# A change to a kernel

A Trainium2 kernel in Tile. Each change is traced through the code before it is run; then its result is given, and at the end why.

## The inputs

From the reference program:

~~~python
D_MODEL = 1024
BATCH = 1
SEQ = 1024
DEPTH = 1
CTX_LEN = 256
GRID_W = 64
N_HEADS = 8
QK_NOPE_DIM = 128
QK_ROPE_DIM = 64
V_HEAD_DIM = 128
Q_RANK = 384
KV_RANK = 256
ROPE_AXIS_DIM = QK_ROPE_DIM // 2
ROPE_BASE = 10000.0
Q_BLOCK = 128
S5_WIDTH = D_MODEL // 2
S5_GROUP = 16
S5_GROUPS = S5_WIDTH // S5_GROUP
S5_STATE = 64
S5_DT_MIN = 1e-3
S5_DT_MAX = 1e-1
PEER_HEADS = 8
PEER_N_KEYS = 128
PEER_EXPERTS = PEER_N_KEYS * PEER_N_KEYS
PEER_TOPK = 16
PEER_QUERY_DIM = 256
PEER_HALF = PEER_QUERY_DIM // 2
TOKEN_BLOCK = 128
IN_SPLIT_POINTS = (Q_RANK, Q_RANK + KV_RANK, Q_RANK + KV_RANK + QK_ROPE_DIM, Q_RANK + KV_RANK + QK_ROPE_DIM + S5_WIDTH, Q_RANK + KV_RANK + QK_ROPE_DIM + S5_WIDTH + D_MODEL)
IN_WIDTH = Q_RANK + KV_RANK + QK_ROPE_DIM + S5_WIDTH + 2 * D_MODEL
DEEPNORM_ALPHA = (2.0 * DEPTH) ** 0.25
DEEPNORM_BETA = (8.0 * DEPTH) ** -0.25
LN_EPS = 1e-6
N_MOD = 6
kernel_name = 'hybrid_mla_s5_peer_dit_block'
~~~

The reference program's inputs, by name, type and shape:

~~~text
x: float32 [1, 1024, 1024]
c: float32 [1, 1024]
ctx: float32 [1, 256, 1024]
c_ctx: float32 [1024]
w_mod: float32 [1, 1024, 6144]
b_mod: float32 [1, 6144]
w_in: float32 [1, 1024, 3264]
q_norm_g: float32 [1, 384]
kv_norm_g: float32 [1, 256]
w_uq: float32 [1, 384, 1536]
w_ukv: float32 [1, 256, 2048]
s5_a_re: float32 [1, 2, 32, 64]
s5_a_im: float32 [1, 2, 32, 64]
s5_log_dt: float32 [1, 2, 32]
s5_b_re: float32 [1, 2, 32, 64, 16]
s5_b_im: float32 [1, 2, 32, 64, 16]
s5_c_re: float32 [1, 2, 32, 16, 64]
s5_c_im: float32 [1, 2, 32, 16, 64]
s5_d: float32 [1, 512]
w_glu: float32 [1, 512, 2048]
w_out: float32 [1, 1024, 1024]
ln1_g: float32 [1, 1024]
ln1_b: float32 [1, 1024]
peer_wq: float32 [1, 1024, 2048]
peer_keys: float32 [1, 8, 2, 128, 128]
peer_u: float32 [1, 16384, 1024]
peer_v: float32 [1, 16384, 1024]
ln2_g: float32 [1, 1024]
ln2_b: float32 [1, 1024]
~~~

## The kernel

This version passes the check below. Parts that the changes do not touch are left out, as marked.

~~~python
import math
from contextlib import ExitStack
import concourse.bass as bass
import concourse.tile as tile
from concourse import mybir
from concourse._compat import with_exitstack
F32 = mybir.dt.float32
F32R = mybir.dt.float32r
I32 = mybir.dt.int32
U32 = mybir.dt.uint32
AF = mybir.ActivationFunctionType
ALU = mybir.AluOpType
AX = mybir.AxisListType
PSUM = bass.MemoryType.PSUM
MUL, ADD, SUB = ALU.mult, ALU.add, ALU.subtract
D = 1024
NL = 8
NT = 10
KEYS = 1280
EXPERTS = 16384
EPS = 1e-6
ALPHA = 2.0 ** 0.25
SCALE = 192.0 ** -0.5
GC1 = 0.044715
GC2 = math.sqrt(2.0 / math.pi)
MAGIC = 12582912.0
WBUFS = 4
NRES = 4
NEI = 3
RB = 7
SCB = (2, 2, 2, 2)
SC2 = (1, 1, 1, 1)
CAB = (1, 1, 1, 1)
OHB = (1, 1, 1, 1)
QHB = (2, 2, 1, 2)
H2B = 1
HMB = 3
GROUPS = ((0,), (1, 2), (3, 4, 5), (6, 7))
DENSE = (3, 4, 5)
VEC = (6, 7)
TSTEP = (4, 2, 1)
TPRE = (0, 0, 0)
CHUNK = 32
GTP = 2
STB = 2
FIRST = 0
GSTEP = 6
EB = 8
EBANK = "S"
PRIO = (0, 3000, 3000, 0)
PDENSE = 0
LEAD = (0, 64, 0, 128, 0)
@with_exitstack
def block_kernel(ctx: ExitStack, tc: tile.TileContext, a: dict, out: bass.AP, dbg=None, stop=None):
    nc = tc.nc
    V, S, PE, GP, SY = nc.vector, nc.scalar, nc.tensor, nc.gpsimd, nc.sync
    def dump(name, ap):
        if dbg and name in dbg:
            SY.dma_start(dbg[name], ap)
    def pool(name, bufs=1, side=None, space=None):
        kw = {"name": name, "bufs": bufs}
        if side:
            kw["side"] = side
        if space is not None:
            kw["space"] = space
        return tc.alloc_tile_pool(**kw)
    FI = (GP if FIRST else V).tensor_scalar
    flip = [0]
    def evac(o, i, scale=None):
        flip[0] ^= 1
        if flip[0]:
            if scale is None:
                S.copy(o, i)
            else:
                S.activation(o, i, func=AF.Copy, scale=scale)
        elif scale is None:
            V.tensor_copy(o, i)
        else:
            V.tensor_scalar(o, i, scale, None, op0=MUL)
    const = pool("const")
    eye = const.tile([128, 128], F32, tag="eye", name="eye")
    SY.dma_start(eye, a["eye"])
    iota = const.tile([128, 128], F32, tag="iota", name="iota")
    SY.dma_start(iota, a["iota"])
    cols = pool("cols", bufs=4)
    hm_d = tc.dram_tile([NT, 128, 8 * 128], F32, name="hm_d")
    k_d = tc.dram_tile([8, 128, KEYS], F32, name="k_d")
    v_d = tc.dram_tile([8, 128, NT, 128], F32, name="v_d")
    sg_d = tc.dram_tile([NL, 128, 4, 128], F32, name="sg_d")
    mod_d = tc.dram_tile([4, D], F32, name="mod_d")
    us_d = tc.dram_tile([4, 128, 8, 192], F32, name="us_d")
    kd_d = [tc.dram_tile([240, 64], F32, name="kd_d%d" % q) for q in range(8)]
    h1_d = tc.dram_tile([NL, 128, D], F32, name="h1_d")
    h2_d = tc.dram_tile([NL, 128, D], F32, name="h2_d")
    h2T_d = tc.dram_tile([NL, 128, D], F32, name="h2T_d")
    gT_d = tc.dram_tile([128 * len(DENSE) // CHUNK, 128, 128, CHUNK], F32, name="gT_d")
    def rstd_of(var, eps, mul=1.0, u="", P=None):
        n = list(var.shape)
        P = P or cols
        v = P.tile(n, F32, tag="rs_v" + u, name="rs_v")
        V.tensor_scalar(v, var, mul, eps, op0=MUL, op1=ADD)
        y = P.tile(n, F32, tag="rs_y" + u, name="rs_y")
        t = P.tile(n, F32, tag="rs_t" + u, name="rs_t")
        V.tensor_scalar(y.bitcast(I32), v.bitcast(I32), 1, None, op0=ALU.logical_shift_right)
        V.tensor_scalar(y.bitcast(I32), y.bitcast(I32), -1, 0x5F3759DF, op0=MUL, op1=ADD)
        for _ in range(3):
            if n[1] == 1:
                V.scalar_tensor_tensor(t, y, v, y, op0=MUL, op1=MUL)
            else:
                V.tensor_tensor(t, y, y, op=MUL)
                V.tensor_tensor(t, t, v, op=MUL)
            V.tensor_scalar(t, t, -0.5, 1.5, op0=MUL, op1=ADD)
            V.tensor_tensor(y, y, t, op=MUL)
        return y
    def normalize(xs, u="", P=None):
        n = len(xs)
        P = P or cols
        u += str(n) if n > 1 else ""
        mv = P.tile([128, n, 2], F32, tag="bn_a" + u, name="bn_a")
        for j, x in enumerate(xs):
            st = P.tile([128, 2, 6], F32, tag="bn_s" + u, name="bn_s")
            for i in range(2):
                V.bn_stats(st[:, i, :], x[:, i * 512:(i + 1) * 512])
            V.bn_aggr(mv[:, j, :], st)
        rstd = rstd_of(mv[:, :, 1], EPS, u=u, P=P)
        off = P.tile([128, n], F32, tag="off" + u, name="off")
        V.scalar_tensor_tensor(off, mv[:, :, 0], -1.0, rstd, op0=MUL, op1=MUL)
        for j, x in enumerate(xs):
            S.activation(x, x, func=AF.Identity, scale=rstd[:, j:j + 1], bias=off[:, j:j + 1])
    def transpose8(x, put, tag="tp"):
        for h in range(2):
            pt = bank(tag, "tp", (128, 4, 128))
            for j in range(4):
                k = 4 * h + j
                PE.transpose(pt[:, j, :], x[:, k * 128:(k + 1) * 128], eye)
            put(h, pt)
    kpe_h = const.tile([128, KEYS], F32R, tag="kpe_h", name="kpe_h")
    kpe_l = const.tile([64, KEYS], F32R, tag="kpe_l", name="kpe_l")
    sil = const.tile([128, 8, 2], F32, tag="sil", name="sil")
    qng = const.tile([128, 3], F32, tag="qng", name="qng")
    W = pool("W")
    last = [None]
    def wload(src, shape):
        t = W.tile([128, 2048], F32, tag="w", bufs=WBUFS, name="w")
        n = 1
        for d in shape[1:]:
            n *= d
        names = "abcd"[:len(shape) - 1]
        dims = {names[i]: shape[i + 1] for i in range(len(names))}
        flat = " ".join(names)
        v = t[:, 0:n] if len(shape) == 2 else t[:, 0:n].rearrange(f"p ({flat}) -> p {flat}", **dims)
        last[0] = SY.dma_start(v, src)
        return v
    s5 = pool("s5")
    pre = pool("pre", side="right")
    ckvT = pre.tile([128, 2, KEYS], F32, tag="ckvT", name="ckvT")
    psum = pool("psum", space=PSUM)
    def bank(tag, name, shape=(128, 512)):
        return psum.tile(list(shape), F32, tag=tag, bufs={"tp": 1, "S": 3}.get(tag, 2), name=name)
    def split(hi, lo, x):
        S.copy(hi, x)
        V.tensor_tensor(lo, x, hi.bitcast(F32), op=SUB)
    xt = []
    def load_x(i):
        x = wload((a["x"][2 * i - 2:2 * i] if i else a["ctx"]).rearrange("l p d -> p l d"), [128, 2, D])
        xt.extend([x[:, 0, :], x[:, 1, :]])
    ccT = pre.tile([128, 8, 2], F32, tag="ccT", name="ccT")
    SY.dma_start(ccT, a["ccT"])
    bcol = pre.tile([128, 16], F32, tag="bcol", name="bcol")
# ... lines 170 to 173 left out
    def c32(tag, p=None):
        return (p or s5).tile([128, 32], F32, tag=tag, name=tag)
    are, aim, ldt = c32("are"), c32("aim"), c32("ldt")
    bre = s5.tile([128, 32, 16], F32, tag="Er", name="bre")
    bim = s5.tile([128, 32, 16], F32, tag="Ei", name="bim")
    cre = s5.tile([128, 32, 16], F32, tag="cre", name="cre")
    cni = s5.tile([128, 32, 16], F32, tag="cni", name="cni")
    dsk = s5.tile([16, 32, 16], F32, tag="dsk", name="dsk")
    mrow = pre.tile([128, 512], F32, tag="kv", bufs=3, name="mrow")
    GP.memset(mrow, 0.0)
    pmr = bank("mm", "pmr")
    for k in range(8):
        wt = wload(a["w_mod_a"][k], [128, 2048])
        for j in range(4):
            PE.matmul(pmr[32 * j:32 * j + 2, :], sil[:, k, :], wt[:, j * 512:(j + 1) * 512],
                      start=(k == 0), stop=(k == 7), tile_position=(0, 32 * j))
    with tc.issue_after(last[0].ins if hasattr(last[0], 'ins') else last[0]):
        load_x(0)
        w1 = s5.tile([128, 8, 512], F32, tag="U", name="w1")
# ... lines 193 to 206 left out
    modc = pre.tile([128, 2, 8, 2], F32, tag="modc", name="modc")
# ... lines 208 to 212 left out
    def project(n):
# ... lines 214 to 221 left out
        hm = pre.tile([128, 8, 128], F32, tag="hm", bufs=HMB, name="hm")
        def put(h, pt, hm=hm, cond=cond):
            for j in range(4):
                k = 4 * h + j
                sc, sh = modc[:, 1, k, cond:cond + 1], modc[:, 0, k, cond:cond + 1]
                if j % 2:
                    S.activation(hm[:, k, :], pt[:, j, :], func=AF.Identity, scale=sc, bias=sh)
                else:
                    V.tensor_scalar(hm[:, k, :], pt[:, j, :], sc, sh, op0=MUL, op1=ADD)
        transpose8(x, put, "S")
        S.dma_start(hm_d[n], hm.rearrange("p a b -> p (a b)"))
        pc = bank("mm", "pc", (128, 4, 128))
        for b in range(4):
            for k in range(8):
                PE.matmul(pc[:, b, :], w1[:, k, b * 128:(b + 1) * 128], hm[:, k, :], start=(k == 0), stop=(k == 7))
        su = pre.tile([128, 4, 128], F32, tag="kv", bufs=3, name="su")
        S.copy(su, pc)
# ... lines 239 to 247 left out
    kf, kr, ki, pw2 = c32("kf"), c32("kr"), s5.tile([128, 32], I32, tag="ki", name="ki"), c32("pw2")
# ... lines 249 to 264 left out
    V.tensor_tensor(mag, are, dtt, op=MUL)
# ... lines 266 to 277 left out
    def cmul(o_r, o_i, xr, xi, yr, yi, ta, tb, eng=None):
        e = eng or V
        e.tensor_tensor(ta, xr, yr, op=MUL)
        e.tensor_tensor(tb, xi, yi, op=MUL)
        e.tensor_tensor(o_r, ta, tb, op=SUB)
        e.tensor_tensor(ta, xr, yi, op=MUL)
        e.tensor_tensor(tb, xi, yr, op=MUL)
        e.tensor_tensor(o_i, ta, tb, op=ADD)
# ... lines 286 to 290 left out
    def csquare(r, i):
        V.tensor_tensor(sq[0], r, r, op=MUL)
        V.tensor_tensor(sq[1], i, i, op=MUL)
        V.tensor_tensor(sq[2], r, i, op=MUL)
        V.tensor_tensor(r, sq[0], sq[1], op=SUB)
        V.tensor_tensor(i, sq[2], sq[2], op=ADD)
# ... lines 297 to 299 left out
    ulr = s5.tile([128, 8, 32], F32, tag="ulr", name="ulr")
    uli = s5.tile([128, 8, 32], F32, tag="uli", name="uli")
# ... lines 302 to 306 left out
    tb1 = s5.tile([128, 32, 16], F32, tag="Et", name="tb1")
    tb2 = s5.tile([128, 32, 16], F32, tag="Et8", name="tb2")
    ph0r = s5.tile([128, 32, 32], F32, tag="ph0r", name="ph0r")
    ph0i = s5.tile([128, 32, 32], F32, tag="ph0i", name="ph0i")
# ... lines 311 to 318 left out
    pwr = s5.tile([128, 9, 32], F32, tag="pwr", name="pwr")
    pwi = s5.tile([128, 9, 32], F32, tag="pwi", name="pwi")
# ... lines 321 to 328 left out
    V.tensor_tensor(den, are, are, op=MUL)
# ... lines 330 to 333 left out
    V.tensor_tensor(fr, am1, are, op=MUL)
# ... lines 335 to 341 left out
    bbr = s5.tile([128, 32, 16], F32, tag="bbr", name="bbr")
    bbi = s5.tile([128, 32, 16], F32, tag="bbi", name="bbi")
    tb3 = s5.tile([128, 32, 16], F32, tag="z", name="tb3")
    tb4 = s5.tile([128, 32, 16], F32, tag="yv", name="tb4")
    cmul(bbr, bbi, fr.unsqueeze(2).to_broadcast([128, 32, 16]), fi.unsqueeze(2).to_broadcast([128, 32, 16]),
         bre, bim, tb3, tb4)
    er = s5.tile([128, 32, 8], F32, tag="er", name="er")
    ei = s5.tile([128, 32, 8], F32, tag="ei", name="ei")
    rr = s5.tile([128, 32, 8], F32, tag="rr", name="rr")
    ri = s5.tile([128, 32, 8], F32, tag="ri", name="ri")
# ... lines 352 to 359 left out
    def s5_build(q):
# ... lines 361 to 363 left out
        Er = s5.tile(sh8, F32, tag="Er", name="Er")
        Ei = s5.tile(sh8, F32, tag="Ei", name="Ei")
        Et = s5.tile(sh8, F32, tag="Et", name="Et")
# ... lines 367 to 374 left out
        ks = s5.tile([128, 3, 64], F32, tag="ks", name="ks")
# ... lines 376 to 393 left out
        t["T"] = s5.tile([128, 8, 4, 16], F32, tag="T", bufs=2, name="T")
# ... lines 395 to 398 left out
        for i, E in ((0, Er), (1, Ei)):
# ... lines 400 to 402 left out
            m = s5.tile([128, 4, 128], F32, tag="Pm%d" % i, name="Pm")
            S.copy(m, pp)
            t["P"].append(m)
        Rr = s5.tile(sh8, F32, tag="Rr", bufs=2, name="Rr")
        Ri = s5.tile(sh8, F32, tag="Ri", bufs=2, name="Ri")
        Et8 = s5.tile(sh8, F32, tag="Et8", name="Et8")
# ... lines 409 to 417 left out
        phr = s5.tile([128, 4, 160], F32, tag="phr", bufs=2, name="phr")
        phi = s5.tile([128, 4, 160], F32, tag="phi", bufs=2, name="phi")
        p1t = s5.tile([128, 4, 64], F32, tag="p1t", name="p1t")
        p2t = s5.tile([128, 4, 64], F32, tag="p2t", name="p2t")
# ... lines 422 to 431 left out
        t["ph"] = phr, phi
        return t
    def s5_states(q, t):
        t["st"] = []
        for i in range(2):
            Pm = t["P"][i]
            st = s5.tile([128, 4, 160], F32, tag="st%d" % i, bufs=2, name="st")
            for h in range(2):
# ... lines 440 to 444 left out
                S.copy(st[:, 2 * h:2 * h + 2, :], pS)
            t["st"].append(st)
    def s5_out(q, t):
        g0 = 4 * q
# ... lines 449 to 451 left out
        w1t = s5.tile([128, 4, 160], F32, tag="w1t", name="w1t")
        w2t = s5.tile([128, 4, 160], F32, tag="w2t", name="w2t")
        dec = s5.tile([128, 4, 160], F32, tag="dec", name="dec")
        gr = s5.tile([128, 4, 160], F32, tag="gr", bufs=2, name="gr")
        gi = s5.tile([128, 4, 160], F32, tag="gi", bufs=2, name="gi")
# ... lines 457 to 475 left out
        yv = s5.tile([128, 8, 4, 16], F32, tag="yv", name="yv")
        pY = bank("acc", "pY", (128, 4, 8, 16))
        for g in range(4):
            PE.matmul(pY[:, g], U[:, g0 + g, 32:160], T[:, :, g, :], start=True, stop=False)
            PE.matmul(pY[:, g], Hr[:, g, :], Rm[0][:, g], start=False, stop=False)
            PE.matmul(pY[:, g], Hi[:, g, :], Rm[1][:, g], start=False, stop=True)
        S.copy(yv, pY.rearrange("p g l c -> p l g c"))
        if dbg and "y%d" % q in dbg:
            dump("y%d" % q, yv)
        yf = yv.rearrange("p l g c -> p (l g c)")
        z = s5.tile([128, 512], F32, tag="z", name="z")
# ... lines 487 to 490 left out
        V.scalar_tensor_tensor(z, z, 1.0, yf, op0=ADD, op1=MUL)
        lo = 64 * (q % 2)
        for h in range(2):
            pt = bank("acc", "ptg", (128, 4, 128))
            zt = s5.tile([64, 4, 128], F32, tag="zt", bufs=1, name="zt")
# ... lines 496 to 498 left out
            S.activation(zt, pt[0:64], func=AF.Copy, scale=0.5)
            S.dma_start(sg_d[4 * h:4 * h + 4, lo:lo + 64, q // 2, :].rearrange("l p c -> p l c"), zt)
    zero4 = s5.tile([128, 4, 1], F32, tag="zero4", name="zero4")
    GP.memset(zero4, 0.0)
    parts = [s5_build(0)]
    w1b = [wload(a["w_in1"][:, k:k + 4, 0:384], [128, 4, 384]) for k in (0, 4)]
    wk = [wload(a["w_ukv"][:, k, :], [128, 2048]) for k in range(2)]
    U = s5.tile([128, 32, 192], F32, tag="U", name="U")
    ul = us_d.rearrange("b (g c) l j -> l c (b g) j", c=16)
# ... lines 508 to 510 left out
    kng = pre.tile([128, 2], F32, tag="kng", name="kng")
    SY.dma_start(kng, a["kv_norm_g"])
    ropt = pre.tile([128, 8, 128], F32, tag="ropt", name="ropt")
    SY.dma_start(ropt, a["rope_tok"])
    def compress(n):
        lat = n - 2
        ctxt = lat < 0
        hm = pre.tile([128, 8, 128], F32, tag="hm", bufs=HMB, name="hm")
        SY.dma_start(hm.rearrange("p a b -> p (a b)"), hm_d[n])
        pb = bank("mm", "pb")
        w = 320 if ctxt else 384
        for k in range(8):
            PE.matmul(pb[:, 0:w], hm[:, k, :], w1b[k // 4][:, k % 4, 0:w], start=(k == 0), stop=(k == 7))
        junk = pre.tile([128, 256], F32, tag="junk", name="junk")
        ss = cols.tile([128, 1], F32, tag="ss", name="ss")
        S.activation(junk, pb[:, 0:256], func=AF.Square, accum_out=ss)
        rk = rstd_of(ss, EPS, 1.0 / 256)
        nrm = pre.tile([128, 384], F32, tag="nrm", bufs=2, name="nrm")
        S.activation(nrm[:, 0:256], pb[:, 0:256], func=AF.Copy, scale=rk)
        if ctxt:
            S.copy(nrm[:, 256:320], pb[:, 256:320])
            S.copy(nrm[:, 320:384], pb[:, 256:320])
        else:
            tmp = pre.tile([128, 128], F32, tag="ktmp", name="ktmp")
            V.tensor_tensor(tmp, pb[:, 256:384], ropt[:, lat, :], op=MUL)
            V.tensor_tensor(nrm[:, 256:320], tmp[:, 0:64], tmp[:, 64:128], op=ADD)
            S.copy(nrm[:, 320:384], nrm[:, 256:320])
# ... lines 538 to 545 left out
    def values(n):
        for h in range(2):
            ps = bank("mm", "pv")
            for k in range(2):
                PE.matmul(ps, ckvT[:, k, n * 128:(n + 1) * 128], wk[k][:, 1024 + h * 512:1536 + h * 512],
                          start=(k == 0), stop=(k == 1))
            vt = pre.tile([128, 512], F32, tag="kv", bufs=3, name="vt")
            S.copy(vt, ps)
            S.dma_start(v_d[4 * h:4 * h + 4, :, n, :].rearrange("h p d -> p h d"), vt.rearrange("p (h d) -> p h d", h=4))
    def keys(h, c0, c1):
        ps = bank("mm", "pk")
        for k in range(2):
            PE.matmul(ps[:, 0:c1 - c0], wk[k][:, h * 128:(h + 1) * 128], ckvT[:, k, c0:c1],
                      start=(k == 0), stop=(k == 1))
        kt = pre.tile([128, 512], F32, tag="kv", bufs=3, name="kt")
        S.copy(kt[:, 0:c1 - c0], ps[:, 0:c1 - c0])
        S.dma_start(k_d[h, :, c0:c1], kt[:, 0:c1 - c0])
    for n in range(NT):
        if n < 8:
            s5_states(n, parts[n])
        if n < 7:
            parts.append(s5_build(n + 1))
        if 0 < n < 9:
            s5_out(n - 1, parts[n - 1])
        compress(n)
        if n:
# ... lines 572 to 582 left out
    dump("KT", k_d)
    dump("sg", sg_d)
    s5.release()
    pre.release()
    def modulation_rows(M):
        rows = M.tile([128, 512], F32, tag="rows", name="rows")
        brow = M.tile([128, 512], F32, tag="brow", name="brow")
        for r in range(2):
# ... lines 591 to 593 left out
            for k in range(8):
                wt = wload(a["w_mod_b"][r, k], [128, 4, 512])
                for j in range(4):
                    PE.matmul(ps[32 * j:32 * j + 1, :], sil[:, k, 0:1], wt[:, j, :],
# ... lines 598 to 605 left out
    if stop == "pre":
# ... lines 607 to 609 left out
        const.release()
        return
    R = {}
    def open_retrieval():
        R["pp"] = pp = pool("pp", side="right")
        R["rows"] = pool("rows", bufs=RB, side="right")
        R["diag"] = [pp.tile([128, 4, 4, 32], F32, tag="diag%d" % i, name="diag") for i in range(2)]
        for d in R["diag"]:
            V.memset(d, 0.0)
    def fin(i, P):
        t = P.tile([128, D], F32, tag="fin", name="fin")
        SY.dma_start(t, (mod_d[3], a["ln2_g"], a["ln2_b"])[i].partition_broadcast(128))
        return t
    def attention(A, grp, att):
        nt = len(grp)
        ntok = 128 * nt
        cqT = A.tile([128, 3, ntok], F32, tag="cqT", name="cqT")
        rq = A.tile([128, 2, ntok], F32, tag="rq", name="rq")
        SY.dma_start(rq, a["rope_feat"][:, :, 128 * grp[0]:128 * grp[0] + ntok])
        C = pool("C")
        wcq = [wload(a["w_cq"][0:2].rearrange("j p a b -> p j a b"), [128, 2, 8, 128]), wload(a["w_cq"][2], [128, 8, 128])]
        wcq = [wcq[0][:, 0], wcq[0][:, 1], wcq[1]]
        for i, l in enumerate(grp):
            hmT = C.tile([128, 8, 128], F32, tag="hmc", bufs=2, name="hmc")
            SY.dma_start(hmT.rearrange("p a b -> p (a b)"), hm_d[l + 2])
            pa = bank("mm", "pa")
            for j in range(3):
                for k in range(8):
                    PE.matmul(pa[:, j * 128:(j + 1) * 128], hmT[:, k, :], wcq[j][:, k, :], start=(k == 0), stop=(k == 7))
            nq = C.tile([128, 384], F32, tag="nq", name="nq")
            ss = cols.tile([128, 1], F32, tag="ss", name="ss")
# ... lines 641 to 649 left out
        A = pool("A")
        late = []
        def finish(P, sm3, vt, i, h):
            rs = cols.tile([128, 1], F32, tag="smx", name="smx")
            V.tensor_reduce(rs, sm3, axis=AX.X, op=ADD)
            V.reciprocal(rs, rs)
            PT = A.tile([128, NT, 128], F32, tag="PT", name="PT")
            for b0, b1 in ((0, 4), (4, 8), (8, 10)):
                pt = bank("tp", "pt", (128, 4, 128))
                for j in range(b0, b1):
                    PE.transpose(pt[:, j - b0, :], P[:, j * 128:(j + 1) * 128], eye)
                S.copy(PT[:, b0:b1, :], pt[:, 0:b1 - b0, :])
            po = bank("mm", "po")
            for j in range(NT):
                PE.matmul(po[:, 0:128], PT[:, j, :], vt[:, j, :], start=(j == 0), stop=(j == NT - 1))
            S.activation(att[i][:, h * 128:(h + 1) * 128], po[:, 0:128], func=AF.Copy, scale=rs)
        for pr in range(4):
            qn = []
            qr = A.tile([128, ntok], F32, tag="qr", name="qr")
            rl = A.tile([128, ntok], F32R, tag="rl", name="rl")
            q2 = rl.bitcast(F32)
            wq = wload(a["w_uq"][pr], [128, 3, 512])
            for j in (2, 3, 0, 1):
                ps = bank("mm", "pq")
                for k in range(3):
                    PE.matmul(ps[:, 0:ntok], wq[:, k, j * 128:(j + 1) * 128], cqT[:, k, :], start=(k == 0), stop=(k == 2))
                if j < 2:
                    qh = A.tile([128, ntok], F32R, tag="qnh", bufs=2, name="qnh")
                    ql = A.tile([128, ntok], F32R, tag="qnl", bufs=2, name="qnl")
                    split(qh, ql, ps[:, 0:ntok])
                    qn.append((qh, ql))
                else:
                    V.tensor_tensor(qr if j == 2 else q2, ps[:, 0:ntok], rq[:, j - 2, :], op=MUL)
            V.tensor_tensor(qr, qr, q2, op=ADD)
            rh = A.tile([128, ntok], F32R, tag="rh", name="rh")
            split(rh, rl, qr)
            for hh in range(2):
                h = 2 * pr + hh
                lo = 64 * hh
                st = A.tile([128, ntok], F32R, tag="qst", bufs=2, name="qst")
                S.copy(st[0:64], rh[lo:lo + 64].bitcast(F32))
                V.tensor_copy(st[64:128], rl[lo:lo + 64].bitcast(F32))
                kt = wload(k_d[h], [128, KEYS])
                kc = []
                for c in range(3):
                    c0, w = 512 * c, (512 if c < 2 else 256)
                    kh = A.tile([128, w], F32R, tag="kh%d" % c, name="kh")
                    kl = A.tile([128, w], F32R, tag="kl%d" % c, name="kl")
                    split(kh, kl, kt[:, c0:c0 + w])
                    kc.append((kh, kl))
                vt = A.tile([128, NT, 128], F32, tag="vt", bufs=2, name="vh")
                SY.dma_start(vt, v_d[h])
                qh, ql = qn[hh]
                for i in range(nt):
                    ts = slice(i * 128, (i + 1) * 128)
                    mx = cols.tile([128, 3], F32, tag="mx", name="mx")
                    pS = []
                    for c in range(3):
                        c0, w = 512 * c, (512 if c < 2 else 256)
                        cs = slice(c0, c0 + w)
                        ps = bank("S", "pS")[:, 0:w]
                        kh, kl = kc[c]
                        PE.matmul(ps, qh[:, ts], kh, start=True, stop=False)
                        PE.matmul(ps, ql[:, ts], kh, start=False, stop=False)
                        PE.matmul(ps, qh[:, ts], kl, start=False, stop=False)
                        PE.matmul(ps, st[:, ts], kpe_h[:, cs], start=False, stop=False)
                        PE.matmul(ps, st[0:64, ts], kpe_l[:, cs], start=False, stop=True)
                        V.reduce_max(mx[:, c:c + 1], ps, axis=AX.X)
                        pS.append(ps)
                    mb = cols.tile([128, 1], F32, tag="mb", name="mb")
                    V.reduce_max(mb, mx, axis=AX.X)
                    V.tensor_scalar(mb, mb, -SCALE, None, op0=MUL)
                    P = A.tile([128, KEYS], F32, tag="P", bufs=2, name="P")
                    sm3 = cols.tile([128, 3], F32, tag="sm3", name="sm3")
                    for c in range(3):
                        c0, w = 512 * c, (512 if c < 2 else 256)
                        S.activation(P[:, c0:c0 + w], pS[c], func=AF.Exp, scale=SCALE, bias=mb,
                                     accum_out=sm3[:, c:c + 1])
                    late.append((P, sm3, vt, i, h))
                    if len(late) > 1:
                        finish(*late.pop(0))
                yield
        finish(*late.pop(0))
        A.release()
        if dbg and "att" in dbg:
            for i, l in enumerate(grp):
                SY.dma_start(dbg["att"][l], att[i])
    def gates(A, grp, att):
        nt = len(grp)
        hmT, sgT = [], []
        for i, l in enumerate(grp):
            hmT.append(A.tile([128, 8, 128], F32, tag="hmT%d" % i, name="hmT"))
            SY.dma_start(hmT[i].rearrange("p a b -> p (a b)"), hm_d[l + 2])
            sgT.append(A.tile([128, 4, 128], F32, tag="sgT%d" % i, name="sgT"))
            SY.dma_start(sgT[i].rearrange("p a b -> p (a b)"), sg_d[l].rearrange("p a b -> p (a b)"))
        for j in range(4):
            cs = slice(j * 256, (j + 1) * 256)
            wg = [wload(a["w_gm"][j], [128, 8, 256]), wload(a["w_gs"][j], [128, 8, 256])]
            w = wload(a["w_glu"][j], [128, 2, 4, 256])
            wg += [w[:, 0], w[:, 1]]
            for i in range(nt):
                pg = bank("mm", "pg")
                for o, w in ((0, wg[0]), (256, wg[1])):
                    for k in range(8):
                        PE.matmul(pg[:, o:o + 256], hmT[i][:, k, :], w[:, k, :], start=(k == 0), stop=(k == 7))
                tg = A.tile([128, 768], F32, tag="tg", name="tg")
                S.activation(tg[:, 0:512], pg, func=AF.Tanh, scale=0.5)
                pb = bank("mm", "pgl")
                for o, w in ((256, wg[3]), (0, wg[2])):
                    for k in range(4):
                        PE.matmul(pb[:, o:o + 256], sgT[i][:, k, :], w[:, k, :], start=(k == 0), stop=(k == 3))
                S.activation(tg[:, 512:768], pb[:, 256:512], func=AF.Tanh, scale=0.5)
                V.scalar_tensor_tensor(tg[:, 512:768], tg[:, 512:768], 1.0, pb[:, 0:256], op0=ADD, op1=MUL)
                V.scalar_tensor_tensor(tg[:, 512:768], tg[:, 256:512], 1.0, tg[:, 512:768], op0=ADD, op1=MUL)
                V.scalar_tensor_tensor(att[i][:, cs], tg[:, 0:256], 1.0, att[i][:, cs], op0=ADD, op1=MUL)
                V.scalar_tensor_tensor(att[i][:, cs], tg[:, 512:768], 0.5, att[i][:, cs], op0=MUL, op1=ADD)
                yield
    def close(B, H, grp, mT):
        nt = len(grp)
        def table(src):
            t = B.tile([128, D], F32, tag="tab", bufs=5, name="tab")
            SY.dma_start(t, src.partition_broadcast(128))
            return t
        xs = []
        for i, l in enumerate(grp):
            xs.append(B.tile([128, D], F32, tag="x%d" % i, name="xr"))
            SY.dma_start(xs[i], a["x"][l])
        ga = table(mod_d[0])
        ws = [wload(a["w_out"][j], [128, 8, 256]) for j in range(4)]
        tabs = [ga] + [table(t) for t in (a["ln1_g"], a["ln1_b"], mod_d[2], mod_d[1])]
        h2T = []
        C = pool("C", bufs=3)
        for i, l in enumerate(grp):
            x = xs[i]
            for j in range(4):
                cs = slice(j * 256, (j + 1) * 256)
                ps = bank("mm", "po")
                for k in range(8):
                    PE.matmul(ps[:, 0:256], mT[i][:, k, :], ws[j][:, k, :], start=(k == 0), stop=(k == 7))
                t = B.tile([128, 256], F32, tag="ot", bufs=2, name="ot")
                V.tensor_tensor(t, ps[:, 0:256], tabs[0][:, cs], op=MUL)
                V.scalar_tensor_tensor(x[:, cs], x[:, cs], ALPHA, t, op0=MUL, op1=ADD)
            normalize([x], P=C)
            V.tensor_tensor(x, x, tabs[1], op=MUL)
            V.tensor_tensor(x, x, tabs[2], op=ADD)
            S.dma_start(h1_d[l], x)
            h2T.append(H.tile([128, 8, 128], F32, tag="h2T%d" % i, name="h2T"))
            normalize([x], P=C)
            V.tensor_tensor(x, x, tabs[3], op=MUL)
            V.tensor_tensor(x, x, tabs[4], op=ADD)
            if l not in DENSE:
                S.dma_start(h2_d[l], x)
            def put(h, pt, i=i):
                evac(h2T[i][:, 4 * h:4 * h + 4, :], pt)
            transpose8(x, put)
            if l in DENSE:
                S.dma_start(h2T_d[l], h2T[i].rearrange("p k t -> p (k t)"))
        C.release()
        return h2T
    def route(gi, grp, H, h2T):
        B = pool("T%d" % gi, side="right")
        nt = len(grp)
        ntok = 128 * nt
        def top16(vals, idx, src, alt):
            V.max(out=vals[:, 0:8], in_=src)
            V.max_index(out=idx[:, 0:8], in_max=vals[:, 0:8], in_values=src)
            V.match_replace(out=alt, in_to_replace=vals[:, 0:8], in_values=src, imm_value=-3.4e38)
            V.max(out=vals[:, 8:16], in_=alt)
            V.max_index(out=idx[:, 8:16], in_max=vals[:, 8:16], in_values=alt)
        ef = [B.tile([128, 128], F32, tag="ef%d" % i, name="ef") for i in range(nt)]
        for l in grp:
            res[l] = [l, [], None, (B.tile([128, 128], F32, tag="g%d" % l, name="g") if l in DENSE else
                               R["pp"].tile([128, 128], F32, tag="g", bufs=NRES, name="g"))]
        sh4 = [128, 2, 16, 16]
        def choose(i, half, I16, TS, TP):
            cs = slice(64 * half, 64 * half + 64)
            sif = B.tile([128, 4, 2, 16], F32, tag="sif", name="sif")
            V.tensor_copy(sif.rearrange("p h z k -> p (h z) k"), I16)
            pi = B.tile([128, 2, 4, 16], U32, tag="pi", name="pi")
            pf = pi.bitcast(F32)
            V.tensor_scalar(pi[:, 0], TP, 4, None, op0=ALU.logical_shift_right)
            V.tensor_scalar(pi[:, 1], TP, 15, None, op0=ALU.bitwise_and)
            V.tensor_copy(pf, pi)
            ev = pf
            io = iota[:, 0:16].unsqueeze(1).unsqueeze(1).to_broadcast(sh4)
            for z in range(2):
                for p in (slice(0, 2), slice(2, 4)):
                    oh = B.tile(sh4, F32, tag="oh", bufs=OHB[gi], name="oh")
                    V.tensor_tensor(oh, io, pf[:, z, p].unsqueeze(3).to_broadcast(sh4), op=ALU.is_equal)
                    V.tensor_tensor(oh, oh, sif[:, p, z, :].unsqueeze(2).to_broadcast(sh4), op=MUL)
                    V.tensor_reduce(ev[:, z, p], oh, axis=AX.X, op=ADD)
            V.scalar_tensor_tensor(ef[i][:, cs], ev[:, 0].rearrange("p h k -> p (h k)"), 128.0,
                                   ev[:, 1].rearrange("p h k -> p (h k)"), op0=MUL, op1=ADD)
            g = res[grp[i]][3][:, cs]
            gv = g.rearrange("p (h k) -> p h k", k=16)
            V.tensor_tensor(gv, TS, TS[:, :, 0:1].to_broadcast([128, 4, 16]), op=SUB)
            S.activation(g, g, func=AF.Exp)
            gs = cols.tile([128, 4], F32, tag="gs", name="gs")
# ... lines 848 to 850 left out
            if grp[i] in DENSE:
                return
            ei = R["pp"].tile([128, 64], I32, tag="ei%d" % half, bufs=NRES, name="ei")
            V.tensor_copy(ei, ef[i][:, cs])
            res[grp[i]][1].append(ei)
        for h in range(8):
            if h % 4 == 0:
                I16 = [B.tile([128, 8, 16], U32, tag="I16_%d" % i, name="I16") for i in range(nt)]
                TS = [B.tile([128, 4, 16], F32, tag="TS%d" % i, name="TS") for i in range(nt)]
                TP = [B.tile([128, 4, 16], U32, tag="TP%d" % i, name="TP") for i in range(nt)]
            V16 = B.tile([128, nt, 2, 16], F32, tag="V16", bufs=2, name="V16")
            wq2 = wload(a["peer_wq"][h], [128, 2, 8, 128])
            kt2 = B.tile([128, 2, 128], F32, tag="keysT", bufs=2, name="keysT")
            SY.dma_start(kt2, a["keysT"][:, 2 * h:2 * h + 2, :])
            for z in range(2):
                hz = 2 * (h % 4) + z
                ps = bank("mm", "pqr")
                for i in range(nt):
                    for k in range(8):
                        PE.matmul(ps[:, i * 128:(i + 1) * 128], wq2[:, z, k, :], h2T[i][:, k, :],
                                  start=(k == 0), stop=(k == 7))
                qh = B.tile([128, ntok], F32, tag="qh", bufs=QHB[gi], name="qh")
                S.copy(qh, ps[:, 0:ntok])
                for i in range(nt):
                    pz = bank("mm", "pz")
                    PE.matmul(pz[:, 0:128], qh[:, i * 128:(i + 1) * 128], kt2[:, z, :], start=True, stop=True)
                    sc_ = B.tile([128, 128], F32, tag="sc", bufs=SCB[gi], name="sc")
                    S.copy(sc_, pz[:, 0:128])
                    sc2 = B.tile([128, 128], F32, tag="sc2", bufs=SC2[gi], name="sc2")
                    top16(V16[:, i, z, :], I16[i][:, hz, :], sc_, sc2)
            for i in range(nt):
                cand = B.tile([128, 16, 16], F32, tag="cand", bufs=CAB[gi], name="cand")
                cand2 = B.tile(sh4, F32, tag="oh", bufs=OHB[gi], name="cand2").rearrange("p a b c -> p (a b c)")[:, 0:256]
# ... lines 884 to 886 left out
            if h % 4 == 3:
                for i in range(nt):
                    choose(i, h // 4, I16[i], TS[i], TP[i])
            yield
        places = []
        for i, l in enumerate(grp):
# ... lines 893 to 896 left out
            eiT = R["pp"].tile([128, 128], I32, tag="pli" if l in DENSE else "eiT", bufs=1 if l in DENSE else NEI, name="eiT")
            V.tensor_copy(eiT, pt[:, 0, :])
            if l in DENSE:
                PE.transpose(pt[:, 1, :], res[l][3], eye)
                pl = R["pp"].tile([128, 3, 128], F32, tag="pl", bufs=max(sum(l in DENSE for l in x) for x in GROUPS), name="pl")
# ... lines 902 to 905 left out
                V.tensor_copy(pl[:, 1], eiT)
                places.append((DENSE.index(l), pl))
            else:
                res[l][2] = eiT
# ... lines 910 to 913 left out
    def spread(E):
        while pending:
            i, pl = pending.pop(0)
            for c in range(128 // CHUNK):
                for _ in spread_some(E, i, c, pl):
                    yield
    def spread_some(E, i, c, pl):
        stage = E.tile([128, 128, CHUNK], F32, tag="stage", bufs=STB, name="stage")
        for q in range(0, CHUNK, 4):
            ps = bank(EBANK, "pe", (128, 4, 128))
            for k in range(4):
                t = c * CHUNK + q + k
                first = E.tile([128, 128], F32, tag="first", bufs=EB, name="first")
                second = E.tile([128, 128], F32, tag="second", bufs=EB, name="second")
# ... lines 928 to 933 left out
    def dense(N, grp):
        nt = len(grp)
        ntok = 128 * nt
        hh = N.tile([128, 8, ntok], F32R, tag="hh", name="hh")
        hl = N.tile([128, 8, ntok], F32R, tag="hl", name="hl")
        for i, l in enumerate(grp):
            t = wload(h2T_d[l].rearrange("p (k t) -> p k t", k=8), [128, 8, 128])
            ts = slice(128 * i, 128 * i + 128)
            split(hh[:, :, ts], hl[:, :, ts], t)
        tags = ("acc", "acc", "S", "S", "S", "tp")
        acc = [[bank(tags[2 * i + hf], "fd") for hf in range(2)] for i in range(nt)]
        def halves(x, tag):
            hi, lo = (N.tile(list(x.shape), F32R, tag=tag + n, bufs=2, name=tag) for n in "hl")
            split(hi, lo, x)
            return hi, lo
        def values_of(b, ah, al, vh, vl):
            for i in range(nt):
                ts = slice(128 * i, 128 * i + 128)
                for hf in range(2):
                    cs = slice(512 * hf, 512 * hf + 512)
                    o = acc[i][hf]
                    PE.matmul(o, ah[:, ts], vh[:, cs], start=(b == 0), stop=False)
                    PE.matmul(o, al[:, ts], vh[:, cs], start=False, stop=False)
                    PE.matmul(o, ah[:, ts], vl[:, cs], start=False, stop=(b == EXPERTS // 128 - 1))
        late = None
        for p in range(EXPERTS // 256):
            ut = wload(a["peer_uT"][p], [128, 2, 8, 128])
            vt = wload(a["peer_v"][256 * p:256 * p + 256].rearrange("(c p) d -> p c d", c=2), [128, 2, D])
            if p % GTP == 0:
                gt = N.tile([128, ntok // CHUNK, 2 * GTP, CHUNK], F32, tag="gt", bufs=2, name="gt")
                SY.dma_start(gt, gT_d[:, :, 2 * p:2 * p + 2 * GTP, :].rearrange("c j i t -> j c i t"))
            for c in range(2):
# ... lines 966 to 968 left out
                for k in range(8):
                    PE.matmul(ps, uh[:, k, :], hh[:, k, :], start=(k == 0), stop=False)
                    PE.matmul(ps, ul[:, k, :], hh[:, k, :], start=False, stop=False)
                    PE.matmul(ps, uh[:, k, :], hl[:, k, :], start=False, stop=(k == 7))
                w = N.tile([128, ntok], F32, tag="act", bufs=2, name="act")
                xg = N.tile([128, ntok], F32, tag="xg", bufs=2, name="xg")
# ... lines 975 to 980 left out
                ah = N.tile([128, ntok], F32R, tag="ah", bufs=2, name="ah")
                al = N.tile([128, ntok], F32R, tag="al", bufs=2, name="al")
                split(ah, al, w)
                if late:
                    values_of(*late)
# ... lines 986 to 990 left out
    def score(l, ei, dots):
        pp, rows = R["pp"], R["rows"]
        h2 = pp.tile([128, D], F32, tag="h2", bufs=H2B, name="h2")
        SY.dma_start(h2, h2_d[l])
        for s in range(128):
            ub = rows.tile([128, D], F32, tag="row", name="ub")
            GP.indirect_dma_start(out=ub, out_offset=None, in_=a["peer_u"],
                                  in_offset=bass.IndirectOffsetOnAxis(ap=ei[s // 64][:, s % 64:s % 64 + 1], axis=0))
            V.scalar_tensor_tensor(ub, ub, 1.0, h2, op0=MUL, op1=MUL, accum_out=dots[:, s:s + 1])
            yield
    def retrieve(ls):
        before = iter(())
        lead = 0
        for l in ls:
# ... lines 1005 to 1007 left out
            dots = R["pp"].tile([128, 128], F32, tag="dots", bufs=2, name="dots")
# ... lines 1009 to 1019 left out
    def weighted(l, ei, eiT, g, dots):
        pp, rows, diag = R["pp"], R["rows"], R["diag"]
        z = pp.tile([128, 128], F32, tag="zz", name="zz")
# ... lines 1023 to 1028 left out
        if l in VEC:
            f = pp.tile([128, D], F32, tag="f", name="f")
            for s in range(128):
                vb = rows.tile([128, D], F32, tag="row", name="vb")
# ... lines 1033 to 1040 left out
        else:
            pt = bank("acc", "ptW")
            PE.transpose(pt[:, 0:128], z, eye)
            wT = pp.tile([128, 128], F32, tag="wT", bufs=2, name="wT")
# ... lines 1045 to 1047 left out
            for b in range(8):
# ... lines 1049 to 1053 left out
                for jj in range(4):
                    for q in range(4):
                        t = 32 * q + 4 * b + jj
                        vb = rows.tile([128, D], F32, tag="row", name="vb")
# ... lines 1058 to 1064 left out
    def settle(l, acc, pp, u="f"):
        f = pp.tile([128, D], F32, tag="f", name="f") if isinstance(acc, list) else acc
        gt = fin(0, pp)
        if isinstance(acc, list):
            for hf in range(2):
                V.tensor_tensor(f[:, hf * 512:(hf + 1) * 512], acc[hf], gt[:, hf * 512:(hf + 1) * 512], op=MUL)
        else:
            V.tensor_tensor(f, f, gt, op=MUL)
        h1 = pp.tile([128, D], F32, tag="h1", name="h1")
# ... lines 1074 to 1076 left out
        V.tensor_tensor(f, f, fin(1, pp), op=MUL)
        V.tensor_tensor(f, f, fin(2, pp), op=ADD)
        SY.dma_start(out[l], f)
    def front(gi, grp, before):
        AM = pool("AM%d" % gi)
        att = [AM.tile([128, D], F32, tag="att%d" % i, name="att") for i in range(len(grp))]
        A = pool("Q")
        if gi == 0:
            M = pool("M", side="right")
# ... lines 1086 to 1098 left out
        E = pool("E%d" % gi)
        A = pool("G%d" % gi)
# ... lines 1101 to 1111 left out
        H = pool("H%d" % gi, side="right")
        A = pool("MT%d" % gi)
        mT = []
        for i in range(len(grp)):
            mT.append(A.tile([128, 8, 128], F32, tag="mT%d" % i, name="mT"))
            def put(h, pt, i=i):
                evac(mT[i][:, 4 * h:4 * h + 4, :], pt, scale=0.5)
            transpose8(att[i], put)
        B = pool("B%d" % gi)
# ... lines 1121 to 1123 left out
        AM.release()
        return route(gi, grp, H, h2T)
    res = {}
    steps = iter(())
    sparse = retrieve([l for l in range(NL) if l not in DENSE])
    for gi, grp in enumerate(GROUPS):
        with tc.high_priority(offset=PRIO[gi]):
# ... lines 1131 to 1133 left out
    with tc.high_priority(offset=PRIO[-1]):
        for _ in steps:
            pass
        E = pool("E")
# ... lines 1138 to 1141 left out
    N = pool("N")
    with tc.high_priority(offset=PDENSE):
# ... lines 1144 to 1152 left out
def _rope_tables():
    import numpy as np
    t = np.arange(1024)
    inv = np.power(np.float32(10000.0), -np.arange(0, 32, 2, dtype=np.float32) / np.float32(32))
    ar = (t // 64).astype(np.float32)[:, None] * inv
    ac = (t % 64).astype(np.float32)[:, None] * inv
    cos = np.concatenate([np.cos(ar), np.cos(ar), np.cos(ac), np.cos(ac)], 1).astype(np.float32)
    sin = np.concatenate([-np.sin(ar), np.sin(ar), -np.sin(ac), np.sin(ac)], 1).astype(np.float32)
    return cos, sin
def _layout(inputs):
    import numpy as np
# ... lines 1164 to 1166 left out
    def kblk(w, n):
        k = w.shape[0] // 128
        return w.reshape(k, 128, w.shape[1] // n, n).transpose(2, 1, 0, 3)
    o["x"] = g["x"].reshape(128, 8, 1024).transpose(1, 0, 2)
    o["ctx"] = g["ctx"].reshape(32, 8, 1024).transpose(1, 0, 2).reshape(2, 128, 1024)
# ... lines 1172 to 1180 left out
    o["w_cq"] = kblk(wi[:, :384], 128)
    o["w_gm"] = kblk(wi[:, 1216:2240], 256)
    o["w_gs"] = kblk(wi[:, 2240:3264], 256)
    o["w_glu"] = kblk(g["w_glu"][0], 256).reshape(2, 4, 128, 4, 256).transpose(1, 2, 0, 3, 4)
    o["w_out"] = kblk(g["w_out"][0], 256)
    o["peer_wq"] = kblk(g["peer_wq"][0], 128).reshape(8, 2, 128, 8, 128).transpose(0, 2, 1, 3, 4)
# ... lines 1187 to 1215 left out
    o["iota"] = np.tile(np.arange(128, dtype=np.float32), (128, 1))
    return {k: np.ascontiguousarray(v) for k, v in o.items()}
def kernel(**inputs):
    import numpy as _np
# ... lines 1220 to 1223 left out
    arrays = {f"in_{k}": v for k, v in _layout(inputs).items()}
    nc = _bacc.Bacc("TRN2", target_bir_lowering=False, num_devices=1)
    aps = {}
    for name, v in arrays.items():
        aps[name[3:]] = nc.dram_tensor(name, v.shape, _mybir.dt.from_np(v.dtype), kind="ExternalInput").ap()
    out = nc.dram_tensor("out_0_dram", (8, 128, 1024), F32, kind="ExternalOutput").ap()
# ... lines 1230 to 1232 left out
    got = _np.asarray(r.results[0]["out_0_dram"])
    return _np.ascontiguousarray(got.transpose(1, 0, 2)).reshape(1, 1024, 1024)
~~~

## The check

Each version is built for the chip and then run in the instruction-level simulator with its race detector on. The run must end, and the outputs must be finite and agree with the reference within bounds. A version can fail by a data race, a semaphore race, a deadlock, NaN or inf, wrong values, a read of memory that it has not written, or a refusal by the build. The simulator fills memory that was never written with NaN and refuses most reads of bytes that still belong to an earlier tile. Tile gives a tile its slot at its first write; tiles of one tag take their slots in the order in which the code first writes them, while other ready work may be reordered; a deadlock over slots is found when the kernel is built.

## Change 1, to the kernel above

~~~diff
--- before.py
+++ after.py
@@ -42,9 +42,10 @@
 TPRE = (0, 0, 0)
 CHUNK = 32
 GTP = 2
-STB = 2
+STB = 1
 FIRST = 0
 GSTEP = 6
+GWB = 2
 EB = 8
 EBANK = "S"
 PRIO = (0, 3000, 3000, 0)
@@ -736,28 +737,33 @@
                 SY.dma_start(dbg["att"][l], att[i])
     def gates(A, grp, att):
         nt = len(grp)
+        def parts(x, tag, bufs=1):
+            hi, lo = (A.tile(list(x.shape), F32R, tag=tag + n, bufs=bufs, name=tag) for n in "hl")
+            split(hi, lo, x)
+            return hi, lo
+        def product(o, x, w, n):
+            for k in range(n):
+                PE.matmul(o, x[0][:, k, :], w[0][:, k, :], start=(k == 0), stop=False)
+                PE.matmul(o, x[1][:, k, :], w[0][:, k, :], start=False, stop=False)
+                PE.matmul(o, x[0][:, k, :], w[1][:, k, :], start=False, stop=(k == n - 1))
         hmT, sgT = [], []
         for i, l in enumerate(grp):
-            hmT.append(A.tile([128, 8, 128], F32, tag="hmT%d" % i, name="hmT"))
-            SY.dma_start(hmT[i].rearrange("p a b -> p (a b)"), hm_d[l + 2])
-            sgT.append(A.tile([128, 4, 128], F32, tag="sgT%d" % i, name="sgT"))
-            SY.dma_start(sgT[i].rearrange("p a b -> p (a b)"), sg_d[l].rearrange("p a b -> p (a b)"))
+            hmT.append(parts(wload(hm_d[l + 2].rearrange("p (a b) -> p a b", a=8), [128, 8, 128]), "hm%d" % i))
+            sgT.append(parts(wload(sg_d[l], [128, 4, 128]), "sg%d" % i))
         for j in range(4):
             cs = slice(j * 256, (j + 1) * 256)
-            wg = [wload(a["w_gm"][j], [128, 8, 256]), wload(a["w_gs"][j], [128, 8, 256])]
-            w = wload(a["w_glu"][j], [128, 2, 4, 256])
-            wg += [w[:, 0], w[:, 1]]
+            wg = [parts(wload(a[n][j], [128, 8, 256]), "w", GWB) for n in ("w_gm", "w_gs")]
+            w = parts(wload(a["w_glu"][j].rearrange("p a b c -> p (a b) c"), [128, 8, 256]), "w", GWB)
+            wg += [(w[0][:, 0:4], w[1][:, 0:4]), (w[0][:, 4:8], w[1][:, 4:8])]
             for i in range(nt):
                 pg = bank("mm", "pg")
                 for o, w in ((0, wg[0]), (256, wg[1])):
-                    for k in range(8):
-                        PE.matmul(pg[:, o:o + 256], hmT[i][:, k, :], w[:, k, :], start=(k == 0), stop=(k == 7))
+                    product(pg[:, o:o + 256], hmT[i], w, 8)
                 tg = A.tile([128, 768], F32, tag="tg", name="tg")
                 S.activation(tg[:, 0:512], pg, func=AF.Tanh, scale=0.5)
                 pb = bank("mm", "pgl")
                 for o, w in ((256, wg[3]), (0, wg[2])):
-                    for k in range(4):
-                        PE.matmul(pb[:, o:o + 256], sgT[i][:, k, :], w[:, k, :], start=(k == 0), stop=(k == 3))
+                    product(pb[:, o:o + 256], sgT[i], w, 4)
                 S.activation(tg[:, 512:768], pb[:, 256:512], func=AF.Tanh, scale=0.5)
                 V.scalar_tensor_tensor(tg[:, 512:768], tg[:, 512:768], 1.0, pb[:, 0:256], op0=ADD, op1=MUL)
                 V.scalar_tensor_tensor(tg[:, 512:768], tg[:, 256:512], 1.0, tg[:, 512:768], op0=ADD, op1=MUL)
~~~

### Trace

**1. Inventory.**
- Hunk 1: `STB` goes from 2 to 1, so tag "stage" in `E` has one slot. The new constant `GWB = 2` is added.
- Hunk 2, head of `gates`: it adds local functions `parts` (two F32R tiles, tags `tag+"h"` and `tag+"l"`, filled by `split`) and `product` (three matmuls per k).
- Hunk 2, activations: `hmT`/`sgT` become F32R pairs, tags hm0h, hm0l, sg0h, sg0l and so on, one slot each, loaded through `wload` (tag "w" in pool `W`, 4 slots).
- Hunk 2, weights: gm, gs and glu become F32R pairs, all with tag "w" in `A`, hence "wh" and "wl", two slots each.
- Hunk 2, products: the `pg` and `pb` loops call `product`. Banks are still tag "mm" (2 slots).

**2. STB.** `stage = E.tile([128, 128, CHUNK], ..., bufs=STB)` is 128*32*4 = 16 KiB per slot. With one slot, chunk c+1 writes after chunk c's readers finish. Could chunk c need chunk c+1? Each `spread_some` call makes one stage and the calls run in sequence. The lines that store the stage are left out, so nothing further is claimed about them.

**3. Names and shapes.** `parts` is also a list in the outer function, but `def parts` inside `gates` is local, and `s5_build` results are not used here.
- `hm_d[l + 2]` is [128, 1024]. With `a=8` it becomes [128, 8, 128], the shape given to `wload`.
- `sg_d[l]` is [128, 4, 128], and it matches.
- `w_glu` is laid out by `.reshape(2, 4, 128, 4, 256).transpose(1, 2, 0, 3, 4)`, so `[j]` is [128, 2, 4, 256] and "(a b)" gives [128, 8, 256]. Block a=0 is rows 0:4 and a=1 is 4:8, so `wg[2]` and `wg[3]` keep their meaning.

The comprehension variable `n` and the loop variable `w` shadow nothing that is needed later. Names close.

**4. Operand legality.** Is an F32R pair legal as both matmul operands? `attention` does `PE.matmul(ps, qh[:, ts], kh, ...)` on F32R tiles made by the same `split`. In the `split` calls of `gates`, `S.copy(hi, x)` and `V.tensor_tensor(lo, x, hi.bitcast(F32), op=SUB)` both write SBUF from SBUF at partition 0, which satisfies the same-start-quadrant condition for two Vector inputs. Every byte of both halves is written before the matmuls read them.

**5. Accumulation in a bank.** `pg` holds two groups, columns 0:256 and 256:512. The first runs 8*3 = 24 matmuls, with start at k=0 on the first and stop at k=7 on the third. Then the second starts. The Trainium skill's PSUM page says a starting matmul clears the written-bits of the whole bank, not its data. Group one has finished by then and only its data is read. `pb` likewise runs 12 matmuls at 256 and then 12 at 0. The arithmetic hi*hi + lo*hi + hi*lo drops only lo*lo. Values hold.

**6. Pool W slots.** For a two-token-block group, four activation loads come first; each slot is freed once its `split` has read it. The weight loads follow, each also freed by its own `split`. However, a `split` can run only once its destination slot exists, which leads to the count for "wh".

**7. Tags "wh" and "wl": how many are live?** Per j, `parts(..., "w", GWB)` is called three times: gm, gs, glu. Call these w0, w1, w2. The tag has two slots. All three are read inside `for i in range(nt)`: w0 and w1 by `pg`, then w2 by `pb`, for every i. So w2 takes its slot only when w0 is released, which is after w0's last reader, in trip i = nt-1.

**8. Group 0, nt = 1.** `GROUPS[0]` is `(0,)`. For j=0:
- w0 and w1 fill the slots.
- The i=0 `pg` reads w0 for 24 matmuls, which is its last reader, so slot 0 frees.
- `split` writes w2 there.
- `pb` reads w2.
- At j=1, gm takes w1's slot (w1's last reader was the second half of `pg`), and gs takes w2's slot after `pb`.

The same holds at j=2 and j=3. Nothing is circular.

**9. Group 1, nt = 2.** `GROUPS[1]` is `(1, 2)`. At j=0:
- w0 and w1 hold both slots.
- i=0: `pg0` takes an "mm" bank and reads w0 and w1. Tanh reads it.
- i=0: `pb0 = bank("mm", "pgl")` has as its first write `product(pb[:, 256:512], sgT[0], wg[3], 4)`, which reads w2.
- w2 is unwritten: its `split` needs w0's slot.
- w0 still has a reader in i=1: `product(pg[:, 0:256], hmT[1], wg[0], 8)` into `pg1`.

Question: can `pg1` be computed before `pb0`, since reordering of ready work is allowed?

**10. Testing that escape.** `pg1` is also tag "mm". Tiles of one tag are first written in the order in which the code writes them: pg0, pb0, pg1, pb1. So `pg1`'s first matmul cannot get a bank ahead of `pb0`'s first matmul. A free bank does not help, because the order within the tag holds it back. Nor can w2 overtake w0: the "wh" slots are both occupied, and w1 too is read by `pg1` (columns 256:512). The cycle is:
- w2's first write waits for the release of w0 (or w1);
- that release waits for the matmuls into `pg1`;
- `pg1`'s first write waits for `pb0`'s first write;
- `pb0`'s first write reads w2.

"wl" is held up with it, since the subtraction that writes the low half of w2 reads its high half. Other "mm" users interleaved by `front` (lines partly left out) can only add earlier or later entries; they release neither w0 nor w1.

**11. The former code at this spot.** Formerly three `wload` tiles per j were live out of `WBUFS = 4`, so all three weights existed before trip i=0. The new pairs have 2 slots against 3 live. Group 2 (nt = 3) and group 3 (nt = 2) meet the same cycle, later.

**12. Space.** For nt=3 pool G goes from 3*(4+2)+3 = 21 KiB to 3*(8+4)+32+3 = 71 KiB, offset by 16 KiB from "stage" if that is open. Neighbouring pools depend on left-out lines, so the total cannot be formed. A refusal for space remains possible but is not shown.

**13. Weighing.** Shapes, operands, accumulation and the stage slot hold on the printed lines. The slot cycle in group 1 at j=0 exists on every schedule that keeps tag order, and the build should find it. The unformed space total is a weaker second possibility. The forecast is a deadlock over "wh"/"wl" and "mm".

Verdict before the run: it deadlocks (chance of passing: 4 in 100).

### Result

The version deadlocked.

~~~text
DeadlockException: Deadlock detected!
Tile fin_14102 (needed by I-14103, InstDMACopy from kernel.py::622) is waiting for a slot of tag 'fin' (without tag= or offset=, a tile's tag is its name) of pool 'pp' (bufs=1); all of that tag's slots are held by fin_14072.
Tile keysT_9343 (needed by I-9344, InstDMACopy from kernel.py::870) is waiting for a slot of tag 'keysT' (without tag= or offset=, a tile's tag is its name) of pool 'T1' (bufs=2); all of that tag's slots are held by keysT_8940, keysT_9039.
Tile w_6894 (needed by I-6896, InstTensorCopy from kernel.py::162) is waiting for a slot of tag 'wh' of pool 'G1' (bufs=2); all of that tag's slots are held by w_6882, w_6888.
Tile w_7240 (needed by I-7241, InstDMACopy from kernel.py::153) is waiting for a slot of tag 'w' (without tag= or offset=, a tile's tag is its name) of pool 'W' (bufs=4); all of that tag's slots are held by w_6892, w_7060, w_7066, w_7072.
If the tiles on a line above must be live at the same time, raise bufs= for their tag or give some of them another tag.
  line 1236, in kernel: with _tile.TileContext(nc, schedule_with_timeline_sim=True) as tc:
~~~

## Trying a fix

Steps 7 to 10 found this fault. Tile w_6894, needed by the tensor copy at line 162, is the high half of the third weight in G1. Both "wh" slots are held by w_6882 and w_6888, the gm and gs halves. The "w" line fits: w_6892 keeps its W slot, likely as that copy's source. A repair must let one weight finish before the third is split; using gm for all blocks first needs no third slot.

~~~diff
--- before.py
+++ after.py
@@ -754,20 +754,24 @@
             cs = slice(j * 256, (j + 1) * 256)
             wg = [parts(wload(a[n][j], [128, 8, 256]), "w", GWB) for n in ("w_gm", "w_gs")]
+            for i in range(nt):
+                pm = bank("mm", "pgm")
+                product(pm[:, 0:256], hmT[i], wg[0], 8)
+                tm = A.tile([128, 256], F32, tag="tm", name="tm")
+                S.activation(tm, pm[:, 0:256], func=AF.Tanh, scale=0.5)
+                V.scalar_tensor_tensor(att[i][:, cs], tm, 1.0, att[i][:, cs], op0=ADD, op1=MUL)
             w = parts(wload(a["w_glu"][j].rearrange("p a b c -> p (a b) c"), [128, 8, 256]), "w", GWB)
             wg += [(w[0][:, 0:4], w[1][:, 0:4]), (w[0][:, 4:8], w[1][:, 4:8])]
             for i in range(nt):
                 pg = bank("mm", "pg")
-                for o, w in ((0, wg[0]), (256, wg[1])):
-                    product(pg[:, o:o + 256], hmT[i], w, 8)
-                tg = A.tile([128, 768], F32, tag="tg", name="tg")
-                S.activation(tg[:, 0:512], pg, func=AF.Tanh, scale=0.5)
+                product(pg[:, 0:256], hmT[i], wg[1], 8)
+                tg = A.tile([128, 512], F32, tag="tg", name="tg")
+                S.activation(tg[:, 0:256], pg[:, 0:256], func=AF.Tanh, scale=0.5)
                 pb = bank("mm", "pgl")
                 for o, w in ((256, wg[3]), (0, wg[2])):
                     product(pb[:, o:o + 256], sgT[i], w, 4)
-                S.activation(tg[:, 512:768], pb[:, 256:512], func=AF.Tanh, scale=0.5)
-                V.scalar_tensor_tensor(tg[:, 512:768], tg[:, 512:768], 1.0, pb[:, 0:256], op0=ADD, op1=MUL)
-                V.scalar_tensor_tensor(tg[:, 512:768], tg[:, 256:512], 1.0, tg[:, 512:768], op0=ADD, op1=MUL)
-                V.scalar_tensor_tensor(att[i][:, cs], tg[:, 0:256], 1.0, att[i][:, cs], op0=ADD, op1=MUL)
-                V.scalar_tensor_tensor(att[i][:, cs], tg[:, 512:768], 0.5, att[i][:, cs], op0=MUL, op1=ADD)
+                S.activation(tg[:, 256:512], pb[:, 256:512], func=AF.Tanh, scale=0.5)
+                V.scalar_tensor_tensor(tg[:, 256:512], tg[:, 256:512], 1.0, pb[:, 0:256], op0=ADD, op1=MUL)
+                V.scalar_tensor_tensor(tg[:, 256:512], tg[:, 0:256], 1.0, tg[:, 256:512], op0=ADD, op1=MUL)
+                V.scalar_tensor_tensor(att[i][:, cs], tg[:, 256:512], 0.5, att[i][:, cs], op0=MUL, op1=ADD)
                 yield
     def close(B, H, grp, mT):
~~~

After the first loop gm has no reader left, so glu takes its slot; gs and glu are then the only two live weights. Every "mm" tile written before glu needs only gm. The scratch tiles take 1 + 2 KiB, the former 3 KiB, so pool G does not grow, and the count of yields stays. The arithmetic on `att` keeps its order. A space or slot fault in left-out lines could still show, but passing is likelier. Chance of passing: 85 in 100.

The patched version passed the check.

The run confirms that the slot cycle is gone and that no space or slot fault remains for the check; the patched version was not run on a chip. The patch cures the fault and keeps the F32R pairs, `GWB = 2` and `STB = 1`. The try's "A repair must let one weight finish before the third is split" is too strict: a third slot in each of "wh" and "wl" would also break this cycle, for 16 KiB more in pool G, and no run shows whether that fits. The patch gives up one shared bank and Tanh for gm and gs, so a token block takes three "mm" tiles per j where two served. "Every "mm" tile written before glu needs only gm" holds for the same j only: earlier trips' tiles also read that trip's gs and glu.

## Why change 1 failed

When a tile is first written, its tag needs a slot for it beside one for each earlier tile whose remaining reads cannot run before that write. A tile that later trips of `for i in range(nt)` still read stays live, and those reads cannot run early when the PSUM tile they write is ordered behind one that needs the missing weight. The "mm" link rests on the stated rule of tag order; the message does not name it. Before the change the three unsplit weights lay in 'W', where `WBUFS = 4` held them all.

On a chip. The build stops while the instructions are being ordered, so no program exists and nothing reaches a chip.

The trace in hindsight. The forecast was right. Steps 7, 9 and 10 decided it and hold: three live pairs against two slots, met first at nt = 2, with "mm" order closing the escape. The matmul counts of step 5 and the 21 and 71 KiB of step 12 hold when recounted. Step 2 rested on left-out stage lines and step 12 on left-out pools. The patched version keeps `STB = 1` and leaves pool G at 71 KiB for three token blocks, since `tm` and `tg` take 1 + 2 KiB in place of 3, so both doubts are settled for the build and the check.

To carry over. When separately loaded weights are moved into one tag with fewer slots, count the tiles still to be read in later trips of the inner loop at nt = 2 and above, and check whether first-write order in a shared PSUM tag stops those reads from running early.
